# A change to a kernel

A Trainium2 kernel in raw Bass. Each change is traced through the code before it is run; then its result is given, and at the end why.

## The inputs

From the reference program:

~~~python
D_MODEL = 2048
BATCH = 1
SEQ = 256
DEPTH = 1
MLA_HEADS = 16
MLA_Q_RANK = 512
MLA_KV_RANK = 256
MLA_NOPE_DIM = 128
MLA_ROPE_DIM = 64
MLA_V_DIM = 128
ROPE_THETA = 10000.0
SWA_Q_HEADS = 32
SWA_KV_HEADS = 4
SWA_HEAD_DIM = 64
SWA_GROUP = SWA_Q_HEADS // SWA_KV_HEADS
WINDOW = 128
BLOCK = 128
REL_BUCKETS = 32
REL_MAX_DIST = 128
D_FF = 5632
CONV_WIDTH = 3
N_BRANCHES = 2
EPS = 1e-6
MLA_WIDTH = MLA_HEADS * MLA_V_DIM
SWA_WIDTH = SWA_Q_HEADS * SWA_HEAD_DIM
SWA_KV_WIDTH = SWA_KV_HEADS * SWA_HEAD_DIM
IN_SPLITS = (MLA_Q_RANK, MLA_KV_RANK, MLA_ROPE_DIM, SWA_WIDTH, SWA_KV_WIDTH, SWA_KV_WIDTH, N_BRANCHES * D_MODEL)
IN_COLS = MLA_Q_RANK + MLA_KV_RANK + MLA_ROPE_DIM + SWA_WIDTH + 2 * SWA_KV_WIDTH + N_BRANCHES * D_MODEL
HEAD_DIM = 128
GRID_W = 64
Q_BLOCK = 128
A_Q_HEADS = 8
A_KV_HEADS = 2
A_GROUP = A_Q_HEADS // A_KV_HEADS
B_HEADS = 8
WIN_ROWS_MAX = 8
WIN_COLS = 16
A_WIDTH = A_Q_HEADS * HEAD_DIM
B_WIDTH = B_HEADS * HEAD_DIM
D_FF_2 = 4 * D_MODEL
def setup_inputs(seed=0):
    out = dict(first_inputs(seed))
    for name, value in second_inputs(seed + 1).items():
        if name != "x":
            out[name + "_2"] = value
    return out
def setup_inputs(seed=0):
    import zlib
    import numpy as np
    out = dict(_drawn_inputs(seed))
    spreads = {}
    factors = {'ffn_conv_b': 8.0,
     'q_norm_2': 8.0,
     'k_norm_2': 8.0,
     'pre_ple_norm_2': 7.006,
     'post_ple_norm_2': 2.73,
     'rel_pos_bias_2': 6.293}
    for name, (base, spread) in spreads.items():
        noise = np.random.default_rng([zlib.crc32(name.encode()), seed]).standard_normal(out[name].shape)
        drawn = base * np.exp(spread * noise) if base else spread * noise
        out[name] = __import__('jax').numpy.asarray(drawn.astype(out[name].dtype))
    for name, factor in factors.items():
        out[name] = (out[name] * factor).astype(out[name].dtype)
    return out
~~~

## The kernel

This version passes the check below. Parts that the changes do not touch are left out, as marked.

~~~python
import math
from contextlib import ExitStack
import numpy as np
import concourse.bass as bass
from concourse import mybir
F32 = mybir.dt.float32
F32R = mybir.dt.float32r
ALU = mybir.AluOpType
ACT = mybir.ActivationFunctionType
AX_X = mybir.AxisListType.X
P = 128
SEQ = 256
TB = SEQ // P
D = 2048
KT = D // P
# ... lines 16 to 18 left out
H1A, H1B = 32, FF1 // P - 32
H2A = FF2 // P // 2
MLA_HEADS = 16
SWA_HEADS = 32
# ... lines 23 to 25 left out
COLS = 512
UNIT = 2048
# ... lines 28 to 33 left out
HEAD_SCALE = 1.0 / math.sqrt(128)
BAND = 3 * P
# ... lines 36 to 43 stand in the diff
_u = 0
for _n, (_c, _) in STAGES.items():
    UNIT0[_n] = _u
    _u += _c
UNITS = _u
# ... lines 49 to 59 stand in the diff
               ("dn2a", 4), ("dn2b", 4), ("proj", 4), ("gate", 4)):
    CHUNKS[_n] = _c
# ... lines 62 to 72 left out
N_SWA, N_MLA, N_A2, N_B2 = SWA_HEADS // 2, MLA_HEADS // 2, 4, 4
def attention_jobs(block):
# ... lines 75 to 80 stand in the diff
    units, group = STAGES[name]
    turns = units // group
    if turns > 1:
        with engine.Fori(0, turns) as i:
            for k in range(group):
                body(i, k)
    else:
        for k in range(units):
            body(0, k)
class Steps:
    def __init__(self, engine, sem):
        self.engine, self.sem, self.n, self.i, self.per, self.at = engine, sem, 0, 0, 0, 0
    def loop(self, i, per):
        self.i, self.per, self.at = i, per, 0
# ... lines 95 to 105 left out
def program(nc, stream, x, consts, params, post_gains, bucket_table, bucket_hot, rpb, p_t, out):
    with ExitStack() as ctx:
        base = (nc.sbuf_base + 63) // 64 * 64
        KB = 1024
        def at(name, kb, shape, dtype=F32):
            return nc.alloc_sbuf_tensor_at(name, shape, dtype, offset=base + int(kb * KB))
        def sem(name):
            return ctx.enter_context(nc.semaphore(name))
# ... lines 114 to 116 left out
        xt_hi = at("xt_hi", 64, [P, KT, SEQ], F32R)
        xt_lo = at("xt_lo", 80, [P, KT, SEQ], F32R)
        qs = at("qs", 96, [P, 16, TB, P])
        qn = at("qn", 112, [P, 16, TB, P])
# ... lines 121 to 130 left out
        ct_lo = at("ct_lo", 186, [P, 6, SEQ], F32R)
        pr1 = at("pr1", 174, [P, 3, 2, BAND])
# ... lines 133 to 140 stand in the diff
        res = at("res", 112, [P, TB, D])
        hid_hi = at("hid_hi", 128, [P, 32, SEQ], F32R)
        hid_lo = at("hid_lo", 160, [P, 32, SEQ], F32R)
        v2 = at("v2", 128, [P, TB, 1280])
        ka2 = at("ka2", 138, [P, 2, SEQ])
# ... lines 146 to 152 stand in the diff
        hn_a = at("hn_a", 177, [P, SEQ])
        hn_b = at("hn_b", 178, [P, SEQ])
        pr2 = at("pr2", 96, [P, 3, 2, 2, SEQ])
        pt2 = at("pt2", 180, [P, 2, 2, 2, SEQ])
# ... lines 157 to 164 left out
        squares_hid = at("squares_hid", 154, [P, TB, COLS])
        yg_xt = at("yg_xt", 64, [P, TB, D])
        yg_hid = at("yg_hid", 128, [P, TB, D])
        yg_gate = at("yg_gate", 160, [P, TB, D])
        gain_xt = at("gain_xt", 84, [P, D])
        gain_hid = at("gain_hid", 176, [P, D])
        conv = at("conv", 203.5, [P, SEQ])
# ... lines 172 to 178 stand in the diff
        sw_bias = at("sw_bias", 199.5, [P, 2, 2, SEQ])
# ... lines 180 to 182 left out
        ps = ctx.enter_context(nc.psum_tensor("ps", [P, 8, COLS], F32))
        band_dram = nc.dram_tensor("band_bias", (SWA_HEADS, BAND), F32, kind="Internal").ap()
# ... lines 185 to 202 left out
        hi_ready, lo_ready, weights_used = sem("hi_ready"), sem("lo_ready"), sem("weights_used")
        t_act, t_dve, c_act, c_dve = sem("t_act"), sem("t_dve"), sem("c_act"), sem("c_dve")
        consts_in, params_in, res_in, post_in = (sem(n) for n in ("consts_in", "params_in", "res_in", "post_in"))
# ... lines 206 to 215 left out
        kr_moved, kr_ready, kr_copied, ks_copied = (
            sem(n) for n in ("kr_moved", "kr_ready", "kr_copied", "ks_copied"))
        qr_swapped, qr_ready = sem("qr_swapped"), sem("qr_ready")
        bias_in, bias_masked = [sem("bias_in0"), sem("bias_in1")], sem("bias_masked")
        scored, minus_max, exp_done, denom_ready, p_normed, p_turned = (
# ... lines 221 to 228 stand in the diff
        pe_in, pe_hi_ready, pe_lo_ready, sig_ready, e_ready = (
            sem(n) for n in ("pe_in", "pe_hi_ready", "pe_lo_ready", "sig_ready", "e_ready"))
        out_done, y_squared = sem("out_done"), sem("y_squared")
        def flat(ap):
            return ap.rearrange("p a b -> p (a b)")
        def halves(ap):
            return ap.rearrange("p (a t) -> p a t", t=P)
        block = ctx.enter_context(nc.Block())
# ... lines 237 to 258 left out
        def _(pe):
# ... lines 260 to 275 left out
            def all_tiles_read(name):
                _, a, d = TILES[name]
                pe.wait_ge(t_act, a) if a else None
                pe.wait_ge(t_dve, d) if d else None
            def chunks_read(n):
                if n > 0:
# ... lines 282 to 287 stand in the diff
                    for j in range(2):
                        s = half_at(name, i, k, j)
                        wh = w_hi[:, s, :].rearrange("p (c n) -> p c n", n=P)
                        wl = w_lo[:, s, :].rearrange("p (c n) -> p c n", n=P)
                        hi, lo = acts(k)
                        for c in range(8):
                            kt = 8 * j + c
                            if name in AFTER_NORM and k == 0 and kt % 2 == 0:
                                xt_ready(kt + 2)
                            dst = ps[:, (t0 + k) % 4, 0:SEQ]
# ... lines 298 to 305 stand in the diff
                    ch, g = k // per_chunk, k % per_chunk
                    if g == 0 and (ch >= 1 or not isinstance(i, int)):
                        step = group // per_chunk
                        n = c0 + ch - 1
                        pe.wait_ge(c_act, i * step + n)
# ... lines 311 to 313 left out
                    for j in range(2):
                        s = half_at(name, i, k, j)
                        for c in range(2):
# ... lines 317 to 320 left out
                            for tb in range(TB):
                                dst = ps[:, 4 + 2 * ((c0 + ch) % 2) + tb, :]
                                last = three(dst, (hi, lo), (w_hi, w_lo),
# ... lines 324 to 331 stand in the diff
                counts["norm"] += 1
                all_tiles_read(tiles)
# ... lines 334 to 348 left out
            all_tiles_read("qs")
            t_stage("qs", xt, lambda i, k: tile_free("qs", i, k))
# ... lines 351 to 396 left out
            def narrow(name, hi, lo, first_kt, chunks=range(4)):
                for ch in chunks:
                    s = half_at(name, 0, ch // 2, ch % 2)
                    chunks_read(CHUNKS[name] + ch - 1)
                    for kt in range(2):
                        for tb in range(TB):
                            dst = ps[:, 4 + 2 * ((CHUNKS[name] + ch) % 2) + tb, :]
                            last = three(dst, (hi, lo), (w_hi, w_lo),
                                         (slice(None), first_kt + kt, slice(tb * P, (tb + 1) * P)),
                                         (slice(None), s, slice(kt * COLS, (kt + 1) * COLS)), kt == 0, kt == 1)
# ... lines 407 to 413 stand in the diff
                def scores(n):
                    kind, j = jobs[n]
                    g = g0 + n
                    if n >= 2 and jobs[n - 2][0] == "a2":
                        pe.wait_ge(exp_done, g - 1)
# ... lines 419 to 425 stand in the diff
                            last = mm(bank[:, SEQ:BAND], qs[half, j, 0, :], ks[half, j // 4, 0:P],
# ... lines 427 to 440 left out
                def turn(n):
# ... lines 442 to 444 left out
                        pe.wait_ge(pt_act, g)
# ... lines 446 to 452 stand in the diff
                            pe.transpose(bank[:, P:SEQ], pr[:, 0:P], ident)
                            last = pe.transpose(bank[:, SEQ:BAND], pr[:, P:SEQ], ident)
# ... lines 455 to 461 left out
                def values(n):
# ... lines 463 to 467 left out
                    if g >= 2:
                        pe.wait_ge(o_act, g - 1)
# ... lines 470 to 476 stand in the diff
                                dst = ps[64 * h:64 * h + 64, 6 + g % 2, 0:SEQ]
# ... lines 478 to 492 left out
                for n in range(len(jobs) + 2):
                    if n + 1 < len(jobs):
                        scores(n + 1)
                    if n >= 2:
# ... lines 497 to 521 stand in the diff
            def ffn(up, down, per_chunk, per_tile):
                all_tiles_read(up)
                if per_tile == 2:
                    def free(i, k):
                        if k >= 4 or not isinstance(i, int):
                            pe.wait_ge(t_dve, i * 4 + (TILES[up][2] + k - 3))
                else:
                    def free(i, k):
                        if k >= 4 or not isinstance(i, int):
                            pe.wait_ge(hid_product, i * 4 + (HID0[up] + k - 3))
# ... lines 532 to 564 left out
            all_tiles_read("qk2")
            for k in range(26):
# ... lines 567 to 573 left out
                for j in range(2):
# ... lines 575 to 581 left out
                    last.then_inc(weights_used, 1)
                if 1 <= k <= 10:
# ... lines 584 to 596 stand in the diff
            pe.wait_ge(pe_lo_ready, 1)
# ... lines 598 to 603 left out
        def _(act):
# ... lines 605 to 614 left out
            def ahead(name, i, k):
                h = 2 * (UNIT0[name] + k) + LEAD
                step = 2 * STAGES[name][1]
                split_hi(h, i, step)
                split_hi(h + 1, i, step)
            def used(name, i, k, j=1):
                act.wait_ge(weights_used, i * (2 * STAGES[name][1]) + (2 * (UNIT0[name] + k) + j + 1))
# ... lines 622 to 632 left out
            def turned_hi(banks):
# ... lines 634 to 636 left out
                for kt in range(KT):
                    act.wait_ge(turned, 8 * e + 4 + kt // 4 + 1)
# ... lines 639 to 649 stand in the diff
                        for tb in range(TB):
                            ins = activation(junk[:, tb, :], y[:, tb, bass.ds(i * (bound * COLS) + ch * COLS, COLS)],
                                             ACT.Square, scale=D ** -0.5,
                                             accum_out=stat[:, bass.ds(i * bound + (tb * 5 + ch), 1)])
                        ins.then_inc(c_act, 1)
                stage_loop(nc.scalar, name, body)
# ... lines 656 to 697 left out
            for k in range(2):
                ahead("kvk", 0, k)
                for j in range(2):
                    used("kvk", 0, k, j)
                    for tt in range(4):
                        tile = 8 * k + 4 * j + tt
                        if tile % 2 == 0:
                            activation(kn[:, tile, :], ps[:, (TILES["kvk"][0] + tile) % 4, 0:SEQ], ACT.Copy
                                       ).then_inc(t_act, 1)
            for k in range(2):
                ahead("kvv", 0, k)
                for j in range(2):
                    ch = 2 * k + j
# ... lines 711 to 717 stand in the diff
                def exponentials(n):
                    kind, j = jobs[n]
                    g = g0 + n
                    r = g % 2
                    act.wait_ge(minus_max, g + 1)
# ... lines 723 to 728 left out
                    for h in range(2):
                        for blk in range(TB):
                            bias = nm[:, 4 * r + 2 * h + blk:4 * r + 2 * h + blk + 1]
                            total = rs[:, 4 * r + 2 * h + blk:4 * r + 2 * h + blk + 1]
                            if blockno == 1:
                                dst = pr1[:, g % 3, h, 0:SEQ] if blk else pr1[:, g % 3, h, SEQ:BAND]
# ... lines 735 to 741 stand in the diff
                                src, scale = dst, 1.0
                            last = activation(dst, src, ACT.Exp, bias=bias, scale=scale, accum_out=total)
                    last.then_inc(exp_done, 1)
                def turned_out(n):
# ... lines 746 to 748 left out
                        act.wait_ge(pv_done, g - 1)
# ... lines 750 to 762 stand in the diff
                        activation(qn[:, 2 * j:2 * j + 2, :, :].rearrange("p h a t -> p (h a t)"), src, ACT.Copy
                                   ).then_inc(o_act, 1)
                    elif kind == "a2":
                        activation(flat(xt_hi[:, 2 * j:2 * j + 2, :]), src, ACT.Copy).then_inc(o_act, 1)
                    else:
                        dst = xt_hi[:, 8 + 2 * j:10 + 2 * j, :].rearrange("p h (a t) -> p (h a) t", t=P)[:, :, ::-1]
                        activation(dst, src.rearrange("p (a t) -> p a t", t=P), ACT.Copy).then_inc(o_act, 1)
                for n in range(len(jobs) + 2):
                    if n >= 2:
                        turned_out(n - 2)
                    if n < len(jobs):
# ... lines 774 to 797 stand in the diff
            turned_hi(BANKS_T)
# ... lines 799 to 801 left out
                def body(i, k):
                    ahead(name, i, k)
                    if k % 2:
                        n = i * 2 + (HID0[name] + k // 2 + 1)
                        act.wait_ge(conved, n)
                        activation(act_tmp[:, :], conv[:, :], ACT.Gelu_apprx_tanh).then_inc(activated, 1)
                        act.wait_ge(hid_product, n)
                        activation(hid_hi[:, bass.ds(i * 2 + k // 2, 1), :].rearrange("p a t -> p (a t)"),
                                   hid_f[:, :], ACT.Copy).then_inc(hid_hi_ready, 1)
# ... lines 811 to 813 left out
                def body(i, k):
                    ahead(name, i, k)
                    used(name, i, k)
                    n = HID0[name] + k
                    act.wait_ge(hid_product, i * 4 + n)
                    act.wait_ge(hid_hi_ready, i * 4 + n)
                    activation(act_tmp[:, :], ps[:, (TILES[name][0] + k) % 4, 0:SEQ], ACT.Relu).then_inc(t_act, 1)
                    act.wait_ge(t_act, i * 4 + (TILES[name][1] + k + 1))
                    activation(hid_hi[:, bass.ds(i * 4 + k, 1), :].rearrange("p a t -> p (a t)"),
                               act_tmp[:, :], ACT.Square).then_inc(hid_hi_ready, 1)
# ... lines 824 to 826 left out
                def body(i, k):
                    ahead(name, i, k)
                    if k % per_chunk == per_chunk - 1:
                        used(name, i, k)
                        act.wait_ge(c_dve, i * (STAGES[name][1] // per_chunk) + (CHUNKS[name] + k // per_chunk + 1))
                        act.sem_inc(c_act, 1)
# ... lines 833 to 847 left out
            for k in range(26):
# ... lines 849 to 864 left out
                if 1 <= k <= 10:
# ... lines 866 to 868 left out
                        act.wait_ge(hn_done, n)
# ... lines 870 to 877 stand in the diff
            relu_ffn("up2a")
            down("dn2a", H2A // 4)
            relu_ffn("up2b")
            act.wait_ge(pe_in, 16)
            activation(pe_hi[:, :, :], pe_t[:, :, :], ACT.Copy).then_inc(pe_hi_ready, 1)
# ... lines 883 to 916 left out
        def _(dve):
# ... lines 918 to 926 left out
            def ahead(name, i, k):
                h = 2 * (UNIT0[name] + k) + LEAD
                stp = 2 * STAGES[name][1]
                split_lo(h, i, stp)
                split_lo(h + 1, i, stp)
            def used(name, i, k, j=1):
                dve.wait_ge(weights_used, i * (2 * STAGES[name][1]) + (2 * (UNIT0[name] + k) + j + 1))
# ... lines 934 to 1013 left out
                    nc.vector.tensor_copy(dst, halves(ps[:, (TILES["qs"][0] + k) % 4, 0:SEQ])[:, :, ::-1]).then_inc(t_dve, 1)
# ... lines 1015 to 1044 left out
            for r in range(4):
                dve.wait_ge(qr_swapped, r + 1)
                for c in range(2):
# ... lines 1048 to 1052 left out
                    tt(qr[:, tile, :], qr[:, tile, :], rope_b[:, :], ALU.add).then_inc(qr_ready, 1)
            for k in range(2):
                ahead("kvv", 0, k)
                for j in range(2):
                    ch = 2 * k + j
# ... lines 1058 to 1064 stand in the diff
                def maxima(n):
                    kind, j = jobs[n]
                    g = g0 + n
                    r = g % 2
                    dve.wait_ge(scored, g + 1)
# ... lines 1070 to 1087 stand in the diff
                        step(nc.vector.tensor_reduce(mm_, pr, AX_X, ALU.max))
                        ts(m, mm_, -1.0, None, ALU.mult).then_inc(minus_max, 1)
# ... lines 1090 to 1137 left out
                def turned_out(n):
                    g = g0 + n
# ... lines 1140 to 1152 stand in the diff
                           ALU.subtract).then_inc(o_dve, 1)
                    else:
                        dve.wait_ge(o_act, g + 1)
# ... lines 1156 to 1159 left out
                for n in range(len(jobs) + 3):
# ... lines 1161 to 1163 left out
                        turned_out(n - 2)
                    if blockno == 2 and n >= 3:
# ... lines 1166 to 1201 stand in the diff
                        b = 4 + 2 * ((c0 + ch) % 2)
                        cols = bass.ds(i * (chunks * COLS) + ch * COLS, COLS)
                        if add:
                            tt(y[:, :, cols], ps[:, b:b + 2, :], y[:, :, cols], ALU.add).then_inc(c_dve, 1)
# ... lines 1206 to 1249 left out
                def body(i, k):
                    ahead(name, i, k)
                    used(name, i, k)
                    n = HID0[name] + k + 1
                    dve.wait_ge(t_act, i * 4 + (TILES[name][1] + k + 1))
                    dve.wait_ge(hid_lo_ready, i * 4 + (n - 1))
                    stt(out=hid_f[:, :], in0=ps[:, (TILES[name][0] + k) % 4, 0:SEQ], scalar=0.0, in1=act_tmp[:, :],
                        op0=ALU.max, op1=ALU.mult).then_inc(hid_product, 1)
                    dve.wait_ge(hid_product, i * 4 + n)
                    dve.wait_ge(hid_hi_ready, i * 4 + n)
                    at_ = bass.ds(i * 4 + k, 1)
                    tt(hid_lo[:, at_, :].rearrange("p a t -> p (a t)"), hid_f[:, :],
                       hid_hi[:, at_, :].rearrange("p a t -> p (a t)").bitcast(F32), ALU.subtract
                       ).then_inc(hid_lo_ready, 1)
# ... lines 1264 to 1280 left out
            for k in range(26):
# ... lines 1282 to 1288 left out
                if 1 <= k <= 10:
# ... lines 1290 to 1296 left out
                    step(tt(hn_b[:, :], ps[:, 4 + n % 4, SEQ:2 * SEQ], sin_a, ALU.mult))
                    tt(hn_a[:, :], hn_a[:, :], hn_b[:, :], ALU.add)
# ... lines 1299 to 1306 stand in the diff
            relu_ffn("up2a")
            take("dn2a", H2A // 4)
            relu_ffn("up2b")
            dve.wait_ge(c_dve, CHUNKS["dn2b"])
# ... lines 1311 to 1342 left out
        def _(pool):
            dma = nc.gpsimd.dma_start
            tt = nc.gpsimd.tensor_tensor
            dma(cst[:, :], consts).then_inc(consts_in, 16)
            dma(par[:, :], params).then_inc(params_in, 16)
            def load_gains(tile, norm, stage):
                pool.wait_ge(weights_used, 2 * UNIT0[stage] + 1)
                src = bass.AP(tensor=post_gains.tensor, offset=norm * D, ap=[[0, P], [1, D]])
                dma(tile[:, :], src).then_inc(post_in, 16)
            dma(table[0:BUCKETS, :], bucket_table).then_inc(table_in, 16)
            dma(hot[:, :], bucket_hot).then_inc(table_in, 16)
# ... lines 1354 to 1383 left out
            dma(res[:, :, :], x.rearrange("(t p) d -> p t d", p=P)).then_inc(res_in, 16)
            power()
            pre_powers()
# ... lines 1387 to 1407 stand in the diff
            load_gains(gain_hid, 2, "wo2")
            power()
            pre_powers()
            load_gains(gain_xt, 3, "dn2b")
            power()
# ... lines 1413 to 1432 left out
    c0 = np.clip(col - 8, 0, 48)[:, None]
# ... lines 1434 to 1459 left out
def _stream(a):
    w = a["w_in"][0]
    cq, ckv, kr, q_s, k_s, v_s, g = np.split(w, np.cumsum([512, 256, 64, 2048, 256, 256]), axis=1)
# ... lines 1463 to 1469 stand in the diff
    pairs = np.stack([_t_units(up[:, :FF1]), _t_units(up[:, FF1:])], 1)
    down = a["ffn_w_down"][0]
    w2 = a["w_in_2"][0]
    qa, ka, va, qb, kb, vb = np.split(w2, np.cumsum([1024, 256, 256, 1024, 1024]), axis=1)
# ... lines 1474 to 1515 left out
~~~

## The check

Each version is built for the chip and then run in the instruction-level simulator with its race detector on. The run must end, and the outputs must be finite and agree with the reference within bounds. A version can fail by a data race, a semaphore race, a deadlock, NaN or inf, wrong values, a read of memory that it has not written, or a refusal by the build. The simulator fills memory that was never written with NaN and refuses most reads of bytes that still belong to an earlier tile.

## Change 1, to the kernel above

~~~diff
--- before.py
+++ after.py
@@ -36,8 +36,8 @@
 RPB_W = 31 + 2 * 48
 STAGES = {
     "cq": (8, 8), "k1": (3, 3), "qs": (16, 4), "qup": (6, 6), "kvk": (2, 2), "kvv": (2, 2),
-    "merge": (64, 4), "wout": (16, 8), "upA": (2 * H1A, 4), "dnA": (H1A, 16), "upB": (2 * H1B, 4),
-    "dnB": (H1B, H1B), "v2": (10, 10), "qk2": (26, 26), "wo2": (16, 8), "up2a": (H2A, 4),
+    "gate0": (2, 2), "merge": (56, 8), "mergeZ": (6, 6), "wout": (16, 8), "upA": (2 * H1A, 4), "dnA": (H1A, 16), "upB": (2 * H1B, 4),
+    "dnB": (H1B, H1B), "v2": (10, 10), "qk2": (26, 26), "wo2": (16, 16), "up2a": (H2A, 4),
     "dn2a": (H2A, 16), "up2b": (H2A, 4), "dn2b": (H2A, 16), "proj": (2, 2), "gate": (16, 16),
 }
 UNIT0 = {}
@@ -49,11 +49,18 @@
 TILES = {}
 _t = _a = _d = 0
 for _n, _c, _ca, _cd in (("k1", 3, 2, 1), ("qs", 16, 8, 8), ("qup", 24, 12, 12), ("kvk", 16, 8, 8),
-                         ("merge", 64, 32, 32), ("upA", 2 * H1A, 0, 2 * H1A), ("upB", 2 * H1B, 0, 2 * H1B),
+                         ("gate0", 2, 2, 0), ("merge", 56, 28, 28), ("mergeZ", 6, 2, 4), ("upA", 2 * H1A, 0, 2 * H1A), ("upB", 2 * H1B, 0, 2 * H1B),
                          ("qk2", 26, 18, 8), ("up2a", H2A, H2A, 0), ("up2b", H2A, H2A, 0)):
     TILES[_n] = (_t, _a, _d)
     _t, _a, _d = (_t + _c + 3) // 4 * 4, _a + _ca, _d + _cd
 TILES["end"] = (_t, _a, _d)
+MERGE = {
+    "gate0": [("gate", 0, 0), ("gate", 0, 1)],
+    "merge": [("gate", 1, 0), ("gate", 1, 1), ("out", 0, 1), ("out", 0, 0),
+              ("gate", 2, 0), ("gate", 2, 1), ("out", 1, 1), ("out", 1, 0)],
+    "mergeZ": [("gate", 1, 0), ("gate", 1, 1), ("out", 0, 1), ("out", 0, 0), ("out", 1, 1), ("out", 1, 0)],
+}
+MERGE_TILE0 = {"gate0": 0, "merge": 0, "mergeZ": 14}
 CHUNKS = {}
 _c = 0
 for _n, _k in (("cq", 2), ("kvv", 4), ("wout", 4), ("dnA", 4), ("dnB", 4), ("v2", 5), ("wo2", 4),
@@ -75,6 +82,9 @@
     if block == 1:
         return [("swa", j) for j in range(N_SWA)] + [("mla", j) for j in range(N_MLA)]
     return [("a2", j) for j in range(N_A2)] + [("b2", j) for j in range(N_B2)]
+def score_pair(block, g):
+    return 2 * (g % 2) if block == 1 else 6 - 2 * (g % 2)
+TURN_BANK, VALUE_BANK = {1: 4, 2: 0}, {1: 6, 2: 2}
 def score_reads(g):
     return g + 1 if g < N_SWA + N_MLA else g + 1 - N_A2
 def stage_loop(engine, name, body):
@@ -133,8 +143,8 @@
         pt1 = at("pt1", 183, [P, 2, 2, BAND])
         os_lo = at("os_lo", 96, [P, 16, SEQ], F32R)
         om_lo = at("om_lo", 112, [P, 16, SEQ], F32R)
-        om_hi = at("om_hi", 128, [P, 16, SEQ], F32R)
-        os_hi = at("os_hi", 144, [P, 16, SEQ], F32R)
+        os_hi = at("os_hi", 128, [P, 16, SEQ], F32R)
+        om_hi = at("om_hi", 144, [P, 16, SEQ], F32R)
         mg_hi = at("mg_hi", 160, [P, 16, SEQ], F32R)
         mg_lo = at("mg_lo", 176, [P, 16, SEQ], F32R)
         y = at("y", 96, [P, TB, D])
@@ -146,7 +156,7 @@
         qa2 = at("qa2", 140, [P, 8, TB, P])
         qb2 = at("qb2", 148, [P, 8, TB, P])
         kb2 = at("kb2", 156, [P, 8, SEQ])
-        nb_bias = at("nb_bias", 164, [P, 2, 2, 2, SEQ])
+        nb_bias = [at(f"nb_bias{j}", kb, [P, 2, 2, SEQ]) for j, kb in enumerate((164, 168, 188, 108))]
         hn_x = at("hn_x", 172, [P, 2, SEQ])
         hn_sq = at("hn_sq", 174, [P, 2, SEQ])
         hn_r = at("hn_r", 176, [P, SEQ])
@@ -172,7 +182,7 @@
         act_tmp = at("act_tmp", 204.5, [P, SEQ])
         hid_f = at("hid_f", 205.5, [P, SEQ])
         kr = at("kr", 203.5, [P, SEQ])
-        sg = at("sg", 203.5, [P, 2, SEQ])
+        sg = at("sg", 199.5, [P, 2, 2, SEQ])
         mg_f = at("mg_f", 205.5, [P, SEQ])
         rope_b = at("rope_b", 205.5, [P, SEQ])
         stat = at("stat", 206.5, [P, 104])
@@ -221,8 +231,9 @@
             sem(n) for n in ("scored", "minus_max", "exp_done", "denom_ready", "p_normed", "p_turned"))
         score_read, sink_exp = sem("score_read"), sem("sink_exp")
         pt_act, pt_dve, pv_done, o_act, o_dve = (sem(n) for n in ("pt_act", "pt_dve", "pv_done", "o_act", "o_dve"))
-        om_hi_ready, om_lo_ready, gate_sig, merged, mg_hi_ready, mg_lo_ready = (
-            sem(n) for n in ("om_hi_ready", "om_lo_ready", "gate_sig", "merged", "mg_hi_ready", "mg_lo_ready"))
+        os_hi_ready, os_lo_ready, om_hi_ready, om_lo_ready, merged, mg_hi_ready, mg_lo_ready = (
+            sem(n) for n in ("os_hi_ready", "os_lo_ready", "om_hi_ready", "om_lo_ready", "merged", "mg_hi_ready",
+                             "mg_lo_ready"))
         conved, activated, hid_product, hid_hi_ready, hid_lo_ready = (
             sem(n) for n in ("conved", "activated", "hid_product", "hid_hi_ready", "hid_lo_ready"))
         hn_scaled, hn_summed, hn_rooted, hn_done = (sem(n) for n in ("hn_scaled", "hn_summed", "hn_rooted", "hn_done"))
@@ -282,6 +293,8 @@
                     pe.wait_ge(c_act, n)
                     pe.wait_ge(c_dve, n)
             def t_stage(name, acts, free):
+                stage_loop(nc.tensor, name, t_body(name, acts, free))
+            def t_body(name, acts, free):
                 t0 = TILES[name][0]
                 def body(i, k):
                     free(i, k)
@@ -298,8 +311,11 @@
                             last = three(dst, (wh, wl), (hi, lo), (slice(None), c), (slice(None), kt),
                                          kt == 0, kt == KT - 1)
                         last.then_inc(weights_used, 1)
-                stage_loop(nc.tensor, name, body)
-            def n_stage(name, per_chunk, hi, lo, ready=None):
+                return body
+            def n_stage(name, per_chunk, hi, lo):
+                chunks_read(CHUNKS[name])
+                stage_loop(nc.tensor, name, n_body(name, per_chunk, hi, lo))
+            def n_body(name, per_chunk, hi, lo, ready=None):
                 c0 = CHUNKS[name]
                 group = STAGES[name][1]
                 def body(i, k):
@@ -324,8 +340,7 @@
                                              (slice(None), kt, slice(tb * P, (tb + 1) * P)), cols,
                                              kt == 0, kt == 4 * per_chunk - 1)
                         last.then_inc(weights_used, 1)
-                chunks_read(c0)
-                stage_loop(nc.tensor, name, body)
+                return body
             counts = {"norm": 0, "job": 0}
             def pre_norm(tiles, chunks, banks):
                 e = counts["norm"]
@@ -407,7 +422,7 @@
                     last.then_inc(weights_used, 1)
             pe.wait_ge(qr_ready, 8)
             narrow("kvv", ct_hi, ct_lo, 4)
-            def attend(blockno):
+            def attend(blockno, between):
                 jobs = attention_jobs(blockno)
                 g0 = counts["job"]
                 counts["job"] += len(jobs)
@@ -419,7 +434,7 @@
                     elif n >= 2:
                         pe.wait_ge(score_read, score_reads(g - 2))
                     for h in range(2):
-                        bank = ps[:, 2 * (g % 2) + h, :]
+                        bank = ps[:, score_pair(blockno, g) + h, :]
                         half = slice(64 * h, 64 * h + 64)
                         if kind == "swa":
                             mm(bank[:, 0:SEQ], qs[half, j, 1, :], ks[half, j // 4, :], start=True, stop=True)
@@ -446,7 +461,7 @@
                     if blockno == 2 and n >= 1:
                         pe.wait_ge(pt_dve, n)
                     for h in range(2):
-                        bank = ps[:, 4 + h, :]
+                        bank = ps[:, TURN_BANK[blockno] + h, :]
                         if blockno == 1:
                             pr = pr1[:, g % 3, h, :]
                             pe.transpose(bank[:, 0:P], pr[:, SEQ:BAND], ident)
@@ -470,7 +485,7 @@
                     if blockno == 2 and n >= 2:
                         pe.wait_ge(o_dve, n - 1)
                     for h in range(2):
-                        dst = ps[:, 6 + g % 2, h * SEQ:(h + 1) * SEQ]
+                        dst = ps[:, VALUE_BANK[blockno] + g % 2, h * SEQ:(h + 1) * SEQ]
                         if blockno == 1:
                             pt = pt1[:, g % 2, h, :]
                             if kind == "swa":
@@ -497,25 +512,37 @@
                         values(n - 2)
                     if 1 <= n <= len(jobs):
                         turn(n - 1)
-            all_tiles_read("merge")
+                    for work in between.get(n - len(jobs) + 1, ()):
+                        work()
+            def merge(name):
+                _, ta, td = TILES[name]
+                ahead_of = {kind: [sum(u[0] == kind for u in MERGE[name][:k]) for k in range(len(MERGE[name]))]
+                            for kind in ("gate", "out")}
+                operands = [(om_hi, om_lo), (os_hi, os_lo)]
+                def free(i, k):
+                    kind, _, branch = MERGE[name][k]
+                    if name == "gate0":
+                        pe.wait_ge(score_read, N_SWA + N_MLA - 1)
+                    elif kind == "gate":
+                        pe.wait_ge(t_act, i * 4 + (ta + ahead_of["gate"][k] - 1))
+                    else:
+                        if name == "mergeZ" and k >= 4:
+                            pe.wait_ge(t_act, ta + k - 3)
+                        elif td + ahead_of["out"][k] > 1 or not isinstance(i, int):
+                            n = td + ahead_of["out"][k] - 1
+                            pe.wait_ge(t_dve, i * 4 + n)
+                        pe.wait_ge(om_lo_ready if branch == 0 else os_lo_ready, 4)
+                return t_body(name, lambda k: (xt_hi, xt_lo) if MERGE[name][k][0] == "gate"
+                              else operands[MERGE[name][k][2]], free)
+            all_tiles_read("gate0")
             chunks_read(6)
             pe.wait_ge(kr_copied, 16)
             pe.wait_ge(ks_copied, 32)
-            attend(1)
+            gate0 = merge("gate0")
+            attend(1, {0: [lambda: gate0(0, 0)], 1: [lambda: gate0(0, 1)]})
             pe.wait_ge(score_read, N_SWA + N_MLA)
-            _, ta, td = TILES["merge"]
-            def merge_free(i, k):
-                if k == 0:
-                    pe.wait_ge(t_act, i * 2 + (ta - 1))
-                elif k == 1:
-                    pe.wait_ge(t_act, i * 2 + ta)
-                elif k == 2:
-                    pe.wait_ge(t_dve, i * 2 + (td - 1))
-                    pe.wait_ge(om_lo_ready, 8)
-                else:
-                    pe.wait_ge(t_dve, i * 2 + td)
-            operands = [(xt_hi, xt_lo), (xt_hi, xt_lo), (om_hi, om_lo), (os_hi, os_lo)]
-            t_stage("merge", lambda k: operands[k], merge_free)
+            for name in ("merge", "mergeZ"):
+                stage_loop(nc.tensor, name, merge(name))
             pe.wait_ge(o_act, N_SWA + N_MLA)
             pe.wait_ge(mg_lo_ready, 16)
             n_stage("wout", 4, mg_hi, mg_lo)
@@ -584,13 +611,19 @@
                     head_sums(k - 1)
             all_tiles_read("up2a")
             pe.wait_ge(hn_done, 10)
-            attend(2)
             jobs = N_SWA + N_MLA + N_A2 + N_B2
-            pe.wait_ge(o_act, jobs)
-            pe.wait_ge(o_dve, N_A2 + N_B2)
-            pe.wait_ge(score_read, score_reads(jobs - 1))
-            pe.wait_ge(exp_done, jobs)
-            n_stage("wo2", 4, xt_hi, xt_lo)
+            def heads_ready(i, k):
+                if k < 4:
+                    pe.wait_ge(o_act, N_SWA + N_MLA + 2 * k + 2)
+                    pe.wait_ge(o_dve, 2 * k + 2)
+                if k == 0:
+                    pe.wait_ge(score_read, score_reads(jobs - 2))
+                if k == 4:
+                    pe.wait_ge(score_read, score_reads(jobs - 1))
+            wo2 = n_body("wo2", 4, xt_hi, xt_lo, heads_ready)
+            attend(2, {0: [lambda: wo2(0, 0)], 1: [lambda: wo2(0, 1)]})
+            for k in range(2, STAGES["wo2"][0]):
+                wo2(0, k)
             pre_norm("up2a", CHUNKS["dn2a"], BANKS_T)
             ffn("up2a", "dn2a", H2A // 4, 1)
             ffn("up2b", "dn2b", H2A // 4, 1)
@@ -639,11 +672,12 @@
                     c = G_PRE + e * KT + kt
                     activation(xt_hi[:, kt, :], ps[:, banks[kt // 2], (kt % 2) * SEQ:(kt % 2 + 1) * SEQ], ACT.Copy,
                                scale=par[:, c:c + 1]).then_inc(xt_hi_ready, 1)
-            def chunk_squares(name, per_chunk, junk):
+            def chunk_squares(name, per_chunk, junk, begun=0):
                 c0 = CHUNKS[name]
                 bound = STAGES[name][1] // per_chunk
                 def body(i, k):
-                    ahead(name, i, k)
+                    if k >= begun:
+                        ahead(name, i, k)
                     if k % per_chunk == per_chunk - 1:
                         ch = k // per_chunk
                         act.wait_ge(c_dve, i * bound + (c0 + ch + 1))
@@ -711,7 +745,7 @@
                     used("kvv", 0, k, j)
                     activation(v1[:, 0, ch * COLS:(ch + 1) * COLS], ps[:, 4 + 2 * ((CHUNKS["kvv"] + ch) % 2), :],
                                ACT.Copy).then_inc(c_act, 1)
-            def attend(blockno):
+            def attend(blockno, between):
                 jobs = attention_jobs(blockno)
                 g0 = counts["job"]
                 counts["job"] += len(jobs)
@@ -735,7 +769,7 @@
                             else:
                                 dst = pr2[:, g % 3, h, blk, :]
                             if kind == "a2":
-                                src, scale = ps[:, 2 * r + h, blk * SEQ:(blk + 1) * SEQ], HEAD_SCALE
+                                src, scale = ps[:, score_pair(blockno, g) + h, blk * SEQ:(blk + 1) * SEQ], HEAD_SCALE
                                 if h == 0 and blk == 0:
                                     act.wait_ge(p_turned, g - 2)
                             else:
@@ -750,13 +784,13 @@
                     if blockno == 1:
                         activation(pt1[:, g % 2, :, :], ps[:, 4:6, 0:BAND], ACT.Copy).then_inc(pt_act, 1)
                     else:
-                        activation(pt2[:, g % 2, 0, :, :].rearrange("p a b -> p (a b)"), ps[:, 4, :], ACT.Copy
+                        activation(pt2[:, g % 2, 0, :, :].rearrange("p a b -> p (a b)"), ps[:, 0, :], ACT.Copy
                                    ).then_inc(pt_act, 1)
                 def outputs(n):
                     kind, j = jobs[n]
                     g = g0 + n
                     act.wait_ge(pv_done, g + 1)
-                    src = ps[:, 6 + g % 2, :]
+                    src = ps[:, VALUE_BANK[blockno] + g % 2, :]
                     if kind == "swa":
                         activation(qs[:, j, :, ::-1], halves(src[:, 0:SEQ]), ACT.Copy).then_inc(o_act, 1)
                     elif kind == "mla":
@@ -774,24 +808,42 @@
                         exponentials(n)
                     if n >= 2:
                         outputs(n - 2)
-            attend(1)
+                    for work in between.get(n - len(jobs) + 1, ()):
+                        work()
+            def outputs_hi(src, dst, q, done):
+                activation(flat(dst[:, 4 * q:4 * q + 4, :]),
+                           src[:, 4 * q:4 * q + 4, :, :].rearrange("p a b c -> p (a b c)"), ACT.Copy).then_inc(done, 1)
+            def os_hi_part(qq):
+                act.wait_ge(scored, N_SWA + N_MLA)
+                act.wait_ge(o_act, N_SWA)
+                for q in qq:
+                    outputs_hi(qs, os_hi, q, os_hi_ready)
+            def merge(name):
+                _, ta, td = TILES[name]
+                def body(i, k):
+                    ahead(name, i, k)
+                    kind, place, branch = MERGE[name][k]
+                    tile = MERGE_TILE0[name] + place
+                    if kind == "gate":
+                        used(name, i, k)
+                        if tile >= 2:
+                            act.wait_ge(merged, i * 2 + (tile - 1))
+                        activation(sg[:, place % 2, branch, :], ps[:, (TILES[name][0] + k) % 4, 0:SEQ], ACT.Sigmoid
+                                   ).then_inc(t_act, 1)
+                    elif branch == 0:
+                        act.wait_ge(merged, i * 2 + (tile + 1))
+                        dst = mg_hi[:, tile:tile + 1, :] if isinstance(i, int) else mg_hi[:, bass.ds(i * 2 + tile, 1), :]
+                        activation(dst.rearrange("p a t -> p (a t)"), mg_f[:, :], ACT.Copy).then_inc(mg_hi_ready, 1)
+                return body
+            gate0 = merge("gate0")
+            attend(1, {0: [lambda: os_hi_part((0, 1)), lambda: gate0(0, 0)],
+                       1: [lambda: os_hi_part((2, 3)), lambda: gate0(0, 1)]})
             act.wait_ge(o_act, N_SWA + N_MLA)
             act.wait_ge(pv_done, N_SWA + N_MLA)
             for q in range(4):
-                for src, dst in ((qn, om_hi), (qs, os_hi)):
-                    activation(flat(dst[:, 4 * q:4 * q + 4, :]),
-                               src[:, 4 * q:4 * q + 4, :, :].rearrange("p a b c -> p (a b c)"), ACT.Copy
-                               ).then_inc(om_hi_ready, 1)
-            def merge(i, k):
-                ahead("merge", i, k)
-                if k < 2:
-                    used("merge", i, k)
-                    activation(sg[:, k, :], ps[:, (TILES["merge"][0] + k) % 4, 0:SEQ], ACT.Sigmoid).then_inc(t_act, 1)
-                if k == 3:
-                    act.wait_ge(merged, i + 1)
-                    activation(mg_hi[:, bass.ds(i, 1), :].rearrange("p a t -> p (a t)"), mg_f[:, :], ACT.Copy
-                               ).then_inc(mg_hi_ready, 1)
-            stage_loop(nc.scalar, "merge", merge)
+                outputs_hi(qn, om_hi, q, om_hi_ready)
+            for name in ("merge", "mergeZ"):
+                stage_loop(nc.scalar, name, merge(name))
             chunk_squares("wout", 4, squares_hid)
             counts["post"] += 1
             row_squares()
@@ -870,8 +922,8 @@
                     activation(hn_r[:, :], ps[:, 4 + n % 4, 0:SEQ], ACT.Sqrt, scale=1.0 / P, bias=eps_col
                                ).then_inc(hn_rooted, 1)
             act.wait_ge(weights_used, 2 * UNIT0["wo2"])
-            attend(2)
-            chunk_squares("wo2", 4, squares_hid)
+            attend(2, {0: [lambda: ahead("wo2", 0, 0)], 1: [lambda: ahead("wo2", 0, 1)]})
+            chunk_squares("wo2", 4, squares_hid, begun=2)
             counts["post"] += 1
             row_squares()
             turned_hi(BANKS_T)
@@ -1058,7 +1110,7 @@
                     used("kvv", 0, k, j)
                     nc.vector.tensor_copy(v1[:, 1, ch * COLS:(ch + 1) * COLS],
                                           ps[:, 5 + 2 * ((CHUNKS["kvv"] + ch) % 2), :]).then_inc(c_dve, 1)
-            def attend(blockno):
+            def attend(blockno, between):
                 jobs = attention_jobs(blockno)
                 g0 = counts["job"]
                 counts["job"] += len(jobs)
@@ -1070,18 +1122,18 @@
                     m = nm[:, 4 * r:4 * r + 4]
                     if kind == "a2":
                         mm_ = mx[:, 6 * r:6 * r + 4]
-                        step(nc.vector.tensor_reduce(mm_, ps[:, 2 * r:2 * r + 2, :].rearrange("p h (b k) -> p h b k", k=SEQ),
+                        step(nc.vector.tensor_reduce(mm_, ps[:, score_pair(2, g):score_pair(2, g) + 2, :].rearrange("p h (b k) -> p h b k", k=SEQ),
                                                      AX_X, ALU.max))
                         ts(m, mm_, -HEAD_SCALE, None, ALU.mult).then_inc(minus_max, 1)
                         return
                     if g >= 3:
                         dve.wait_ge(p_turned, g - 2)
-                    banks = ps[:, 2 * r:2 * r + 2, :]
+                    banks = ps[:, score_pair(blockno, g):score_pair(blockno, g) + 2, :]
                     if kind == "b2":
                         dve.wait_ge(bias_masked, j + 1)
                         pr = pr2[:, g % 3, :, :, :].rearrange("p h b k -> p (h b) k")
                         stt(out=pr2[:, g % 3, :, :, :].rearrange("p h b k -> p h (b k)"), in0=banks, scalar=HEAD_SCALE,
-                            in1=nb_bias[:, j % 2, :, :, :].rearrange("p h b k -> p h (b k)"),
+                            in1=nb_bias[j].rearrange("p h b k -> p h (b k)"),
                             op0=ALU.mult, op1=ALU.add).then_inc(score_read, 1)
                         dve.wait_ge(score_read, score_reads(g))
                         mm_ = mx[:, 6 * r:6 * r + 4]
@@ -1140,13 +1192,13 @@
                     dve.wait_ge(p_turned, g + 1)
                     if g >= 2:
                         dve.wait_ge(pv_done, g - 1)
-                    nc.vector.tensor_copy(pt2[:, g % 2, 1, :, :].rearrange("p a b -> p (a b)"), ps[:, 5, :]
+                    nc.vector.tensor_copy(pt2[:, g % 2, 1, :, :].rearrange("p a b -> p (a b)"), ps[:, 1, :]
                                           ).then_inc(pt_dve, 1)
                 def outputs(n):
                     kind, j = jobs[n]
                     g = g0 + n
                     dve.wait_ge(pv_done, g + 1)
-                    src = ps[:, 6 + g % 2, :]
+                    src = ps[:, VALUE_BANK[blockno] + g % 2, :]
                     if kind == "a2":
                         dve.wait_ge(o_act, g + 1)
                         tt(flat(xt_lo[:, 2 * j:2 * j + 2, :]), src, flat(xt_hi[:, 2 * j:2 * j + 2, :]).bitcast(F32),
@@ -1166,36 +1218,55 @@
                         outputs(n - 3)
                     if 1 <= n <= len(jobs):
                         denominators(n - 1)
-            attend(1)
+                    for work in between.get(n - len(jobs) + 1, ()):
+                        work()
+            def outputs_lo(src, hi, lo, hi_done, done, q):
+                dve.wait_ge(hi_done, q + 1)
+                tt(flat(lo[:, 4 * q:4 * q + 4, :]), src[:, 4 * q:4 * q + 4, :, :].rearrange("p a b c -> p (a b c)"),
+                   flat(hi[:, 4 * q:4 * q + 4, :]).bitcast(F32), ALU.subtract).then_inc(done, 1)
+            def os_lo_part(qq):
+                for q in qq:
+                    outputs_lo(qs, os_hi, os_lo, os_hi_ready, os_lo_ready, q)
+            attend(1, {1: [lambda: ahead("gate0", 0, 0), lambda: os_lo_part((0, 1)), lambda: os_lo_part((2, 3)),
+                           lambda: ahead("gate0", 0, 1)]})
             for q in range(4):
-                for c, (src, hi, lo) in enumerate(((qn, om_hi, om_lo), (qs, os_hi, os_lo))):
-                    dve.wait_ge(om_hi_ready, 2 * q + c + 1)
-                    tt(flat(lo[:, 4 * q:4 * q + 4, :]), src[:, 4 * q:4 * q + 4, :, :].rearrange("p a b c -> p (a b c)"),
-                       flat(hi[:, 4 * q:4 * q + 4, :]).bitcast(F32), ALU.subtract).then_inc(om_lo_ready, 1)
-            _, ta, td = TILES["merge"]
-            def merge(i, k):
-                ahead("merge", i, k)
-                if k >= 2:
-                    used("merge", i, k)
-                    dve.wait_ge(t_act, i * 2 + (ta + k - 1))
-                    tt(sg[:, k - 2, :], ps[:, (TILES["merge"][0] + k) % 4, 0:SEQ], sg[:, k - 2, :], ALU.mult
-                       ).then_inc(t_dve, 1)
-                if k == 3:
-                    dve.wait_ge(t_dve, i * 2 + (td + 2))
-                    tt(mg_f[:, :], sg[:, 0, :], sg[:, 1, :], ALU.add).then_inc(merged, 1)
-                    dve.wait_ge(merged, i + 1)
-                    dve.wait_ge(mg_hi_ready, i + 1)
-                    tt(mg_lo[:, bass.ds(i, 1), :].rearrange("p a t -> p (a t)"), mg_f[:, :],
-                       mg_hi[:, bass.ds(i, 1), :].rearrange("p a t -> p (a t)").bitcast(F32), ALU.subtract
+                outputs_lo(qn, om_hi, om_lo, om_hi_ready, om_lo_ready, q)
+            def merge(name):
+                _, ta, td = TILES[name]
+                outs = [sum(u[0] == "out" for u in MERGE[name][:k]) for k in range(len(MERGE[name]))]
+                def body(i, k):
+                    ahead(name, i, k)
+                    kind, place, branch = MERGE[name][k]
+                    tile = MERGE_TILE0[name] + place
+                    if kind == "gate":
+                        return
+                    used(name, i, k)
+                    dve.wait_ge(t_act, i * 4 + (TILES["gate0"][1] + 2 * tile + 2))
+                    g = sg[:, place % 2, branch, :]
+                    tt(g, ps[:, (TILES[name][0] + k) % 4, 0:SEQ], g, ALU.mult).then_inc(t_dve, 1)
+                    if branch:
+                        return
+                    dve.wait_ge(t_dve, i * 4 + (td + outs[k] + 1))
+                    if isinstance(i, int) or tile:
+                        dve.wait_ge(mg_lo_ready, i * 2 + tile)
+                    tt(mg_f[:, :], sg[:, place % 2, 0, :], sg[:, place % 2, 1, :], ALU.add).then_inc(merged, 1)
+                    dve.wait_ge(merged, i * 2 + (tile + 1))
+                    dve.wait_ge(mg_hi_ready, i * 2 + (tile + 1))
+                    at_ = bass.ds(i * 2 + tile, 1)
+                    tt(mg_lo[:, at_, :].rearrange("p a t -> p (a t)"), mg_f[:, :],
+                       mg_hi[:, at_, :].rearrange("p a t -> p (a t)").bitcast(F32), ALU.subtract
                        ).then_inc(mg_lo_ready, 1)
-            stage_loop(nc.vector, "merge", merge)
-            def take(name, per_chunk, add=False, yg=None, gain=None):
+                return body
+            for name in ("merge", "mergeZ"):
+                stage_loop(nc.vector, name, merge(name))
+            def take(name, per_chunk, add=False, yg=None, gain=None, begun=0):
                 c0 = CHUNKS[name]
                 chunks = STAGES[name][1] // per_chunk
                 if yg is not None:
                     dve.wait_ge(post_in, 16 * (counts["post"] + 1))
                 def body(i, k):
-                    ahead(name, i, k)
+                    if k >= begun:
+                        ahead(name, i, k)
                     if k % per_chunk == per_chunk - 1:
                         ch = k // per_chunk
                         used(name, i, k)
@@ -1299,8 +1370,8 @@
                     step(nc.vector.reciprocal(hn_r[:, :], hn_r[:, :]))
                     dst = ka2[:, n, :] if n < 2 else qa2[:, n - 2, :, :].rearrange("p a t -> p (a t)")
                     tt(dst, hn_a[:, :], hn_r[:, :], ALU.mult).then_inc(hn_done, 1)
-            attend(2)
-            take("wo2", 4, yg=yg_hid, gain=gain_hid)
+            attend(2, {0: [lambda: ahead("wo2", 0, 0)], 1: [lambda: ahead("wo2", 0, 1)]})
+            take("wo2", 4, yg=yg_hid, gain=gain_hid, begun=2)
             dve.wait_ge(c_act, CHUNKS["wo2"] + 4)
             post_norm(yg_hid)
             turned_lo(BANKS_T, pre_norm())
@@ -1387,21 +1458,19 @@
             load_gains(gain_xt, 1, "dnB")
             power()
             pre_powers()
-            pool.wait_ge(weights_used, 2 * UNIT0["v2"])
+            pool.wait_ge(weights_used, 2 * UNIT0["v2"] + 1)
             nb = cst[:, C_NB:C_NB + 64]
             for j in range(N_B2):
-                if j >= 2:
-                    pool.wait_ge(minus_max, N_SWA + N_MLA + N_A2 + j - 1)
                 for h in range(2):
                     for blk in range(TB):
                         for r in range(2):
                             head = 2 * j + h
                             off = (head * 15 + 7 - (2 * blk + 1 - r)) * RPB_W
                             src = bass.AP(tensor=rpb.tensor, offset=off, ap=[[1, 64], [RPB_W, 4], [1, 64]])
-                            dma(nb_bias[64 * r:64 * r + 64, j % 2, h, blk, :].rearrange("p (a b) -> p a b", b=64),
+                            dma(nb_bias[j][64 * r:64 * r + 64, h, blk, :].rearrange("p (a b) -> p a b", b=64),
                                 src).then_inc(bias_in[j % 2], 16)
                 pool.wait_ge(bias_in[j % 2], 16 * (N_SWA + 8 * (j // 2 + 1)))
-                v = nb_bias[:, j % 2, :, :, :].rearrange("p h b (a k) -> p (h b a) k", k=64)
+                v = nb_bias[j].rearrange("p h b (a k) -> p (h b a) k", k=64)
                 m = nb.rearrange("p (a k) -> p a k", a=1).broadcast_to([P, 16, 64])
                 tt(v, v, m, ALU.add).then_inc(bias_masked, 1)
             dma(pe_t[:, :, :], p_t).then_inc(pe_in, 16)
@@ -1463,7 +1532,10 @@
     kr_sw = np.concatenate([kr[:, 32:], kr[:, :32]], 1)
     g = _t_units(g)
     om, os_ = _t_units(a["w_o_mla"][0]), _t_units(a["w_o_swa"][0])
-    merge = np.stack([g[:16], g[16:], om, os_], 1).reshape(64, P, UNIT)
+    gates, outs = (g[:16], g[16:]), (om, os_)
+    order = [(kind, MERGE_TILE0[name] + turn * 2 + place, branch) for name in ("gate0", "merge", "mergeZ")
+             for turn in range(STAGES[name][0] // STAGES[name][1]) for kind, place, branch in MERGE[name]]
+    merge = np.stack([(gates if kind == "gate" else outs)[branch][tile] for kind, tile, branch in order])
     qu = a["mla_w_q_up"][0].reshape(512, 16, 192)
     kvu = a["mla_w_kv_up"][0].reshape(256, 16, 256)
     up = a["ffn_w_up"][0]
~~~

### Trace

1. Hunks in order.
- STAGES: `merge` (64,4) becomes `gate0` (2,2), `merge` (56,8), `mergeZ` (6,6). `wo2` becomes (16,16).
- TILES gets three rows; `MERGE` and `MERGE_TILE0` are new.
- `score_pair`, `TURN_BANK` and `VALUE_BANK`: block 2 scores in banks 4-7, turns in 0-1, values in 2-3.
- `os_hi` moves to 128 and `om_hi` to 144. `nb_bias` becomes four tiles at 164, 168, 188, 108. `sg` moves to 199.5 and doubles.
- Semaphores: `gate_sig` goes; `os_hi_ready` and `os_lo_ready` come.
- PE: `t_body` and `n_body` are split out; `attend` takes `between`; new merge waits; `heads_ready`; the first two `wo2` units run inside block 2 attention.
- ACT and DVE: `os_hi`/`os_lo` parts, `gate0`, merge bodies, `begun=2` for `wo2`.
- Pool: the bias loop waits for `2 * UNIT0["v2"] + 1` and loses its `minus_max` wait.
- `_stream`: weights are reordered from `MERGE`.

2. Counts. Units: 2+56+6 = 64, so later UNIT0 values stay. `_t` before `gate0` is 60 (4, 20, 44, 60), then `merge` 64, `mergeZ` 120, `upA` 128; all are multiples of 4. `_a`: 30, 32, 60, 62. `_d`: 29, 29, 57, 61. Gates are 2+28+2 = 32 and outs 28+4 = 32, as before.

3. Do the merge waits protect their banks? In `merge`, i=0, k=0 writes bank 0 and waits `t_act` >= 32+0-1 = 31, the first `gate0` sigmoid. k=4 waits for 33, which is k=0's sigmoid. i=1, k=0 waits 4+31 = 35, k=4's sigmoid. Out k=6 waits `t_dve` >= 29+2-1 = 30, k=2's product. At i=6 the last products are 56 and 57; `mergeZ` k=2 and k=3 wait for exactly 56 and 57. `mergeZ` k=4 is bank 0 and waits 60+4-3 = 61; k=5 waits 62. Each count matches.

4. Is an `sg` slot overwritten early? `if tile >= 2` is false for place 1 in every turn, so the sigmoid of tile 3 (i=1) into slot 1 has no own wait. ACT has already passed k=7 of turn 0, `act.wait_ge(merged, i * 2 + (tile + 1))` = 2, so tile 1 has been merged. Place 2 waits `merged` >= 2i+1. `mergeZ` tile 15 waits for 14. The stream order gives gates 1,2 up to 13,14, then 15, and outs 0 to 15, matching the indices.

5. `gate0` inside block 1. At n=23 PE writes bank 0 after `score_read` >= 23; job 22 (banks 0,1) is then read and job 23 holds banks 2,3. `sg` at 199.5 to 203.5 lies on `sw_bias`, last read by DVE for an swa job; ACT has since waited `minus_max` for job 23. `os_hi` at 128 is written after `scored` >= 24 and `o_act` >= 16. The owner of 128 to 144 in block 1 stands in left-out lines.

6. Can step 5's interleaving deadlock? ACT at n=23 has done `turned_out(21)` and `exponentials(23)` before waiting on PE's first gate unit; PE needs `values(21)`, `turn(22)` and `score_read` 23. At n=24 DVE runs `denominators(23)` and then `ahead("gate0", 0, 0)` before `os_lo_part`; PE's second gate unit needs only those low halves. No cycle appears in the printed lines. LEAD and the split waits are left out.

7. Block 2 banks. g=30 scores in 6,7 and g=31 in 4,5. `wo2` starts at chunk 23 (0, 2, 6, 10, 14, 18, 23), so chunk 0 uses banks 6,7 and waits `score_reads(30)` = 27; chunk 1 uses 4,5 and waits 28. Turns in 0,1 and values in 2,3 are disjoint, so the accumulation open in 6,7 keeps its bits. Operands: `wo2(0,0)` needs tiles 0-3, jobs 0 and 1: `o_act` >= 26 and `o_dve` >= 2. `wo2(0,1)` needs 28 and 4. Correct, provided left-out lines 311 to 313 call `ready`. Whether a left-out caller still passes `ready` to `n_stage` cannot be seen.

8. `nb_bias`. Each tile is 2*2*256*4 = 4096 bytes. 188 follows `pt2` (180 to 188); 108 follows `pr2` (96 to 108). The tile at 108 overlaps `y`; the new +1 puts the DMA after a `v2` matmul. The Trainium skill's TensorE page says matmuls complete in program order, so the transposes before it have finished too. Private buffers remove the need for the `minus_max` wait. `bias_in[0]` waits for 16*(16+8) and then 16*(16+16), all DMAs having been counted.

9. Who else keys on the start of `wo2`? The unchanged pool line `load_gains(gain_hid, 2, "wo2")` runs `pool.wait_ge(weights_used, 2 * UNIT0[stage] + 1)` and then a DMA into `gain_hid`. That tile is at 176 with 2048*4 = 8 KiB, so it covers 176 to 184. `pt2` is at 180, [P,2,2,2,256], 8 KiB, with slot 0 at 180 to 184. The two share all of slot 0.

10. What used to order them? PE formerly ran `attend(2)` whole, waited `o_act` and `o_dve` for all jobs, and only then ran `wo2`; the first half's increment meant that `pt2` was dead. Now `wo2(0, 0)` runs at n=7. PE at n=7: `values(5)` (g=29), `turn(6)` (g=30), then `wo2(0,0)`, whose first half raises `weights_used` to 2*UNIT0+1. At n=8 `values(6)` for g=30 reads `pt2[:, 0]`, and for g=30 ACT writes `pt2[:, g % 2, 0]` and DVE `pt2[:, g % 2, 1]`, both slot 0, on waits (`p_turned`, `pv_done`) that the gain DMA takes no part in.

11. Could the pool be held by something else? After the bias loop come `dma(pe_t...)` and `load_gains(gain_hid, 2, "wo2")`. The bias loop's waits are on its own DMAs and it no longer waits on `minus_max`, so it can finish early. The gain DMA's only gate is the first half of `wo2(0,0)`. Nothing orders it against the ACT and DVE writes or the PE reads of slot 0. The conflict holds on every schedule; if it lands late, job 30's turned probabilities are replaced by gains, and if early, the copies overwrite the gain that `take("wo2", ..., gain=gain_hid)` reads.

12. Weighing. The merge reordering and bank swaps hold by count. The overlap of `gain_hid` with `pt2` slot 0 lost its ordering when two `wo2` units moved into the attention loop, and the race detector should report it before any comparison of values. Wrong values would be the consequence and rank second; a build refusal through the unseen `ready` callers is only possible. The forecast is a data race.

Verdict before the run: it fails with a data race (chance of passing: 5 in 100).

### Result

The version failed with a data race.

~~~text
RaceCondition: Single-core race (core 0)
WRITE(gain_hid_108) without proper synchronization with prior op WRITE(pt2_94) which is Activation instruction #1104, but this WRITE is only synchronized with Activation instructions through #1096. The current op is SDMA packets on SWDGE queue 0 (qPoolDynamic) engines 0,1,2,3,4,5,6,7,8,9,10,11,12,13,14,15 (#77 on engine 0).
Prior Instruction I-10926 : ACT Activation wait:S[pv_done]>=29 out=[dt.float32@pt2_94_set:[[2048, 128], [1, 512]]] in=[dt.float32@ps_set:[[4096, 128], [1, 512]], 0, 1, 0] func=ActivationFunctionType.Copy  update:S[pt_act]++1
Current Instruction I-15148 :  PL DMACopy wait:S[weights_used]>=571 out=[dt.float32@gain_hid_108_set:[[2048, 128], [1, 2048]]] in=[dt.float32@in_post_gains_set+4096:[[0, 128], [1, 2048]]] queue=qPoolDynamic mode=Copy oob_is_err=True cce_op=AluOpType.bypass single_packet=False ant_dge_precooked=False  update:S[post_in]+=16
~~~

## Trying a fix

Steps 9 to 11 found it. The Pool DMA into `gain_hid_108`, held only by `weights_used` >= 571, meets the Activation write #1104 to `pt2_94`; its `pv_done` >= 29 is `g - 1` for job 30. The repair must hold the gain load until the last attention job has finished with `pt2`.

~~~diff
--- before.py
+++ after.py
@@ -1475,4 +1475,5 @@
                 tt(v, v, m, ALU.add).then_inc(bias_masked, 1)
             dma(pe_t[:, :, :], p_t).then_inc(pe_in, 16)
+            pool.wait_ge(pv_done, N_SWA + N_MLA + N_A2 + N_B2)
             load_gains(gain_hid, 2, "wo2")
             power()
~~~

The Pool now waits for `pv_done` = 32, reached after `turn(7)` waited for job 30's copies and after both slots' matmul reads. The early `wo2` units stay. PE's last values need no gain, and DVE asks for `post_in` only after its attention, so no cycle is visible. The remaining risk is a second fault behind the race: left-out readers of the `wo2` start, or a bank or space conflict in `wo2`. That risk is moderate, so a pass is likelier than not. Chance of passing: 80 in 100.

The patched version passed the check.

The pass confirms that the new wait closes the race and that no second fault shows in the check; the patched version was not run on a chip. It cures the fault. "Until the last attention job has finished with `pt2`" asks one job too much: by the printed lines `pv_done` = 31 would do, as job 31 uses slot 1, at 184 to 188; that count was not run. With the patch the gain load can no longer run beside the last attention jobs. The early `wo2` units stay.

## Why change 1 failed

The deciding rule, from the race message and the code, is that a DMA may overwrite a buffer that instructions of another engine than its issuer use only behind a wait that covers their last use. Before the change PE gave that cover, by waiting for every `o_act` and `o_dve` before the first `wo2` matmul. A chip is exposed as well: no wait orders the two writes, and gains or probabilities could be lost.

The trace in hindsight. The forecast of a data race was right, and steps 9 to 11 decided it. The "if it lands late" of step 11 is too wide: gains replace job 30's probabilities only if they land before `values(6)` has read slot 0. A later landing harms nothing, but no wait guarantees it.

Step 5 left the owner of 128 to 144 in block 1 open, step 6 left LEAD and the split waits, and step 7 left the call of `ready`; all rest on left-out lines. The patched version passes with those places unchanged, so the check finds no fault there.

To carry over. When part of a later stage is moved forward into an earlier loop, list every wait in the other queues that counts that stage's increments, and check that the buffers released by each wait are really dead at the new, earlier moment.
